# Start-up and RMS-norm rework: reciprocal square root on GpSimd, norm weights folded into one Vector pass, norm-1 weight row broadcast through PSUM, reordered prologue

A Trainium2 kernel in Tile, reviewed for correctness before it was run.

## The reference

~~~python
import math
import jax, jax.numpy as jnp
from jax import lax
import numpy as np
D_MODEL = 1024
BATCH = 1
SEQ = 512
DEPTH = 1
ATTN_HEADS = 8
ATTN_HEAD_DIM = 64
ATTN_QK = ATTN_HEADS * 2 * ATTN_HEAD_DIM
ATTN_V = ATTN_HEADS * 2 * ATTN_HEAD_DIM
Q_BLOCK = 128
REL_BUCKETS = 32
REL_MAX_DIST = 128
SSM_EXPAND = 2
SSM_INNER = SSM_EXPAND * D_MODEL
SSM_HEAD_DIM = 64
SSM_HEADS = SSM_INNER // SSM_HEAD_DIM
SSM_GROUPS = 8
SSM_HEADS_PER_GROUP = SSM_HEADS // SSM_GROUPS
SSM_STATE = 128
SSM_CONV = 4
SSM_CHUNK = 128
SSM_CONV_DIM = SSM_INNER + 2 * SSM_GROUPS * SSM_STATE
FFN_DIM = ((8 * D_MODEL // 3 + 127) // 128) * 128
FFN_CONV = 3
N_BRANCHES = 2
IN_PROJ_SIZES = (ATTN_QK, ATTN_QK, ATTN_V, SSM_INNER, SSM_CONV_DIM, 2 * SSM_HEADS, N_BRANCHES * D_MODEL)
IN_PROJ_DIM = 2 * ATTN_QK + ATTN_V + SSM_INNER + SSM_CONV_DIM + 2 * SSM_HEADS + N_BRANCHES * D_MODEL
RMS_EPS = 1e-6
kernel_name = "hybrid_diffattn_bissd_convglu"
def rms_norm(x, w):
    xf = x.astype(jnp.float32)
    y = xf * lax.rsqrt(jnp.mean(xf * xf, axis=-1, keepdims=True) + RMS_EPS)
    return (y * w.astype(jnp.float32)).astype(x.dtype)
def split_columns(t, sizes):
    idx = np.cumsum(np.array(sizes[:-1])).tolist()
    return jnp.split(t, idx, axis=-1)
def dwconv_centred(u, w, b):
    width = w.shape[0]
    out = lax.conv_general_dilated(
        u, w[:, None, :].astype(u.dtype), window_strides=(1,),
        padding=[(width // 2, width - 1 - width // 2)],
        dimension_numbers=('NWC', 'WIO', 'NWC'), feature_group_count=u.shape[-1])
    return out + b.astype(u.dtype)
def t5_bucket(rel):
    half = REL_BUCKETS // 2
    max_exact = half // 2
    bucket = jnp.where(rel > 0, half, 0)
    n = jnp.abs(rel)
    nf = jnp.maximum(n, 1).astype(jnp.float32)
    large = max_exact + (jnp.log(nf / max_exact) / math.log(REL_MAX_DIST / max_exact)
                         * (half - max_exact)).astype(jnp.int32)
    large = jnp.minimum(large, half - 1)
    return bucket + jnp.where(n < max_exact, n, large)
def diff_attention(q, k, v, q_norm_w, k_norm_w, rel_bias, lam, lambda_init, subln_w):
    b, s, _ = q.shape
    q = rms_norm(q.reshape(b, s, ATTN_HEADS, 2, ATTN_HEAD_DIM), q_norm_w) * (ATTN_HEAD_DIM ** -0.5)
    k = rms_norm(k.reshape(b, s, ATTN_HEADS, 2, ATTN_HEAD_DIM), k_norm_w)
    v = v.reshape(b, s, ATTN_HEADS, 2 * ATTN_HEAD_DIM)
    nblk = s // Q_BLOCK
    q_blocks = jnp.moveaxis(q.reshape(b, nblk, Q_BLOCK, ATTN_HEADS, 2, ATTN_HEAD_DIM), 1, 0)
    kpos = jnp.arange(s, dtype=jnp.int32)
    table = rel_bias.astype(jnp.float32)
    def block(args):
        qb, start = args
        logits = jnp.einsum('bqhmd,bkhmd->bmhqk', qb, k, preferred_element_type=jnp.float32)
        qpos = start + jnp.arange(Q_BLOCK, dtype=jnp.int32)
        bias = table[t5_bucket(kpos[None, :] - qpos[:, None])]
        logits = logits + jnp.transpose(bias, (2, 0, 1))[None, None]
        p = jax.nn.softmax(logits, axis=-1)
        a = p[:, 0] - lam * p[:, 1]
        return jnp.einsum('bhqk,bkhe->bqhe', a.astype(v.dtype), v)
    starts = jnp.arange(nblk, dtype=jnp.int32) * Q_BLOCK
    o = lax.map(block, (q_blocks, starts))
    o = jnp.moveaxis(o, 0, 1).reshape(b, s, ATTN_HEADS, 2 * ATTN_HEAD_DIM)
    o = rms_norm(o, subln_w) * (1.0 - lambda_init)
    return o.reshape(b, s, ATTN_V)
def ssd_scan(xs, dt, a, bm, cm):
    b, s = xs.shape[:2]
    nc = s // SSM_CHUNK
    da = dt * a
    xdt = xs * dt[..., None]
    def to_chunks(t):
        return jnp.moveaxis(t.reshape(b, nc, SSM_CHUNK, *t.shape[2:]), 1, 0)
    mask = jnp.tril(jnp.ones((SSM_CHUNK, SSM_CHUNK), dtype=bool))[None, :, :, None, None]
    def step(state, inp):
        xc, dac, bc, cc = inp
        acs = jnp.cumsum(dac, axis=1)
        seg = acs[:, :, None] - acs[:, None, :]
        decay = jnp.exp(jnp.where(mask, seg, -jnp.inf))
        cb = jnp.einsum('blgn,bsgn->bgls', cc, bc)
        y = jnp.einsum('bgls,blsgr,bsgrp->blgrp', cb, decay, xc)
        y = y + jnp.einsum('blgn,bgrpn,blgr->blgrp', cc, state, jnp.exp(acs))
        to_end = jnp.exp(acs[:, -1:] - acs)
        state = state * jnp.exp(acs[:, -1])[..., None, None] + jnp.einsum('blgn,blgr,blgrp->bgrpn', bc, to_end, xc)
        return state, y
    init = jnp.zeros((b, SSM_GROUPS, SSM_HEADS_PER_GROUP, SSM_HEAD_DIM, SSM_STATE), jnp.float32)
    _, y = lax.scan(step, init, (to_chunks(xdt), to_chunks(da), to_chunks(bm), to_chunks(cm)))
    return jnp.moveaxis(y, 0, 1).reshape(xs.shape)
def bi_ssd(z, xbc, dt_raw, conv_w, conv_b, dt_bias_f, a_log_f, dt_bias_b, a_log_b, d_skip, norm_w):
    b, s, _ = z.shape
    gr = (SSM_GROUPS, SSM_HEADS_PER_GROUP)
    xbc = jax.nn.silu(dwconv_centred(xbc, conv_w, conv_b))
    xs, bm, cm = split_columns(xbc, (SSM_INNER, SSM_GROUPS * SSM_STATE, SSM_GROUPS * SSM_STATE))
    xs = xs.reshape(b, s, *gr, SSM_HEAD_DIM).astype(jnp.float32)
    bm = bm.reshape(b, s, SSM_GROUPS, SSM_STATE).astype(jnp.float32)
    cm = cm.reshape(b, s, SSM_GROUPS, SSM_STATE).astype(jnp.float32)
    dt_raw = dt_raw.astype(jnp.float32)
    dt_f = jax.nn.softplus(dt_raw[..., :SSM_HEADS] + dt_bias_f.astype(jnp.float32)).reshape(b, s, *gr)
    dt_b = jax.nn.softplus(dt_raw[..., SSM_HEADS:] + dt_bias_b.astype(jnp.float32)).reshape(b, s, *gr)
    a_f = -jnp.exp(a_log_f.astype(jnp.float32)).reshape(gr)
    a_b = -jnp.exp(a_log_b.astype(jnp.float32)).reshape(gr)
    y_f = ssd_scan(xs, dt_f, a_f, bm, cm)
    y_b = jnp.flip(ssd_scan(jnp.flip(xs, 1), jnp.flip(dt_b, 1), a_b, jnp.flip(bm, 1), jnp.flip(cm, 1)), 1)
    y = y_f + y_b + d_skip.astype(jnp.float32).reshape(gr)[..., None] * xs
    y = y.reshape(b, s, SSM_INNER) * jax.nn.silu(z.astype(jnp.float32))
    y = rms_norm(y.reshape(b, s, SSM_GROUPS, SSM_INNER // SSM_GROUPS), norm_w.reshape(SSM_GROUPS, -1))
    return y.reshape(b, s, SSM_INNER).astype(z.dtype)
def conv_glu(h, w_up, conv_w, conv_b, w_down):
    u = dwconv_centred(h @ w_up, conv_w, conv_b)
    gate, val = jnp.split(u, 2, axis=-1)
    return (jax.nn.silu(gate) * val) @ w_down
def setup_inputs(seed: int = 0) -> dict:
    key = jax.random.key(seed)
    ks = jax.random.split(key, 32)
    f32 = jnp.float32
    L = DEPTH
    def nrm(k, shape, scale):
        return jax.random.normal(k, shape, f32) * scale
    def gain(k, shape):
        return 1.0 + 0.02 * jax.random.normal(k, shape, f32)
    def dt_bias(k):
        u = jax.random.uniform(k, (L, SSM_HEADS), f32)
        dt = jnp.exp(u * (math.log(0.1) - math.log(0.001)) + math.log(0.001))
        return dt + jnp.log(-jnp.expm1(-dt))
    def a_log(k):
        return jnp.log(jax.random.uniform(k, (L, SSM_HEADS), f32, 1.0, 16.0))
    return {
        "x": jax.random.normal(ks[0], (BATCH, SEQ, D_MODEL), f32),
        "norm1_w": gain(ks[1], (L, D_MODEL)),
        "w_in": nrm(ks[2], (L, D_MODEL, IN_PROJ_DIM), D_MODEL ** -0.5),
        "q_norm_w": gain(ks[3], (L, ATTN_HEAD_DIM)),
        "k_norm_w": gain(ks[4], (L, ATTN_HEAD_DIM)),
        "rel_bias": nrm(ks[5], (REL_BUCKETS, ATTN_HEADS), 0.5),
        "lambda_q1": nrm(ks[6], (L, ATTN_HEAD_DIM), 0.1),
        "lambda_k1": nrm(ks[7], (L, ATTN_HEAD_DIM), 0.1),
        "lambda_q2": nrm(ks[8], (L, ATTN_HEAD_DIM), 0.1),
        "lambda_k2": nrm(ks[9], (L, ATTN_HEAD_DIM), 0.1),
        "subln_w": gain(ks[10], (L, 2 * ATTN_HEAD_DIM)),
        "w_attn_out": nrm(ks[11], (L, ATTN_V, D_MODEL), ATTN_V ** -0.5),
        "ssm_conv_w": nrm(ks[12], (L, SSM_CONV, SSM_CONV_DIM), SSM_CONV ** -0.5),
        "ssm_conv_b": nrm(ks[13], (L, SSM_CONV_DIM), 0.01),
        "dt_bias_f": dt_bias(ks[14]),
        "a_log_f": a_log(ks[15]),
        "dt_bias_b": dt_bias(ks[16]),
        "a_log_b": a_log(ks[17]),
        "d_skip": gain(ks[18], (L, SSM_HEADS)),
        "ssm_norm_w": gain(ks[19], (L, SSM_INNER)),
        "w_ssm_out": nrm(ks[20], (L, SSM_INNER, D_MODEL), SSM_INNER ** -0.5),
        "w_out": nrm(ks[21], (L, D_MODEL, D_MODEL), D_MODEL ** -0.5),
        "norm2_w": gain(ks[22], (L, D_MODEL)),
        "w_ffn_up": nrm(ks[23], (L, D_MODEL, 2 * FFN_DIM), D_MODEL ** -0.5),
        "ffn_conv_w": nrm(ks[24], (L, FFN_CONV, 2 * FFN_DIM), FFN_CONV ** -0.5),
        "ffn_conv_b": nrm(ks[25], (L, 2 * FFN_DIM), 0.01),
        "w_ffn_down": nrm(ks[26], (L, FFN_DIM, D_MODEL), FFN_DIM ** -0.5),
    }
def reference(x, norm1_w, w_in, q_norm_w, k_norm_w, rel_bias, lambda_q1, lambda_k1, lambda_q2, lambda_k2,
              subln_w, w_attn_out, ssm_conv_w, ssm_conv_b, dt_bias_f, a_log_f, dt_bias_b, a_log_b, d_skip,
              ssm_norm_w, w_ssm_out, w_out, norm2_w, w_ffn_up, ffn_conv_w, ffn_conv_b, w_ffn_down):
    for layer in range(DEPTH):
        lambda_init = 0.8 - 0.6 * math.exp(-0.3 * layer)
        h = rms_norm(x, norm1_w[layer])
        proj = h @ w_in[layer]
        q, k, v, z, xbc, dt_raw, gate_logits = split_columns(proj, IN_PROJ_SIZES)
        lam = (jnp.exp(jnp.sum(lambda_q1[layer].astype(jnp.float32) * lambda_k1[layer].astype(jnp.float32)))
               - jnp.exp(jnp.sum(lambda_q2[layer].astype(jnp.float32) * lambda_k2[layer].astype(jnp.float32)))
               + lambda_init)
        attn = diff_attention(q, k, v, q_norm_w[layer], k_norm_w[layer], rel_bias, lam, lambda_init,
                              subln_w[layer]) @ w_attn_out[layer]
        ssd = bi_ssd(z, xbc, dt_raw, ssm_conv_w[layer], ssm_conv_b[layer], dt_bias_f[layer], a_log_f[layer],
                     dt_bias_b[layer], a_log_b[layer], d_skip[layer], ssm_norm_w[layer]) @ w_ssm_out[layer]
        gate_attn, gate_ssd = jnp.split(gate_logits, N_BRANCHES, axis=-1)
        mixed = jax.nn.sigmoid(gate_attn) * attn + jax.nn.sigmoid(gate_ssd) * ssd
        x = x + mixed @ w_out[layer]
        x = x + conv_glu(rms_norm(x, norm2_w[layer]), w_ffn_up[layer], ffn_conv_w[layer], ffn_conv_b[layer],
                         w_ffn_down[layer])
    return x
_drawn_inputs = setup_inputs
def setup_inputs(seed=0):
    import zlib
    import numpy as np
    out = dict(_drawn_inputs(seed))
    spreads = {}
    factors = {'q_norm_w': 6.171,
     'k_norm_w': 7.848,
     'lambda_q1': 5.342,
     'lambda_k2': 8.0,
     'subln_w': 6.313,
     'ssm_conv_b': 7.442,
     'd_skip': 8.0,
     'ssm_norm_w': 5.791,
     'norm2_w': 4.326,
     'ffn_conv_b': 8.0}
    for name, (base, spread) in spreads.items():
        noise = np.random.default_rng([zlib.crc32(name.encode()), seed]).standard_normal(out[name].shape)
        drawn = base * np.exp(spread * noise) if base else spread * noise
        out[name] = __import__('jax').numpy.asarray(drawn.astype(out[name].dtype))
    for name, factor in factors.items():
        out[name] = (out[name] * factor).astype(out[name].dtype)
    return out
~~~

## The kernel before

This version passed the check below.

Parts that the change does not touch are left out, as marked.

~~~python
from contextlib import ExitStack
import concourse.bass as bass
import concourse.tile as tile
from concourse import mybir
from concourse.masks import make_identity
from concourse._compat import with_exitstack
F32 = mybir.dt.float32
F32R = mybir.dt.float32r
I32 = mybir.dt.int32
AF = mybir.ActivationFunctionType
ALU = mybir.AluOpType
AX = mybir.AxisListType
ADD, SUB, MUL, MAX, MIN = ALU.add, ALU.subtract, ALU.mult, ALU.max, ALU.min
P = 128
T = 512
D = 1024
NT = T // P
KD = D // P
HEADS = 8
GROUPS = 8
GH = 4
FFN = 2816
NF = FFN // P
EPS = 1e-6
LAMBDA_INIT = 0.2
CW = 256
HW = 512
C_Q, C_K, C_V, C_Z, C_X, C_B, C_C, C_DT, C_GA, C_GS = (
    0, 1024, 2048, 3072, 5120, 7168, 8192, 9216, 9280, 10304)
O_CW = 0
O_CB = O_CW + 4 * 32
O_SN = O_CB + 32
O_FW = O_SN + 16
O_FB = O_FW + 3 * 2 * NF
O_QN = O_FB + 2 * NF
O_KN = O_QN + 1
O_SUB = O_KN + 1
N_PP = O_SUB + 1
@with_exitstack
def hybrid_block_kernel(ctx: ExitStack, tc, x, w_in, w_attn, w_ssm, w_out, w_up, w_down,
                        pp_d, nw_d, rows_d, hd_d, relb_d, onehot_d, out, dbg=None):
    nc = tc.nc
    PS = bass.MemoryType.PSUM
    def pool(name, side="left", **kw):
        return tc.tile_pool(name=name, bufs=1, side=side, **kw)
    cpool = ctx.enter_context(pool("consts"))
    wpool = ctx.enter_context(pool("weights"))
    yopool = ctx.enter_context(pool("yo"))
    dram = ctx.enter_context(tc.tile_pool(name="dram", bufs=1, space=bass.MemoryType.DRAM))
    psum = ctx.enter_context(tc.tile_pool(name="psum", bufs=1, space=PS))
    hstack = ExitStack()
    hpool = hstack.enter_context(pool("hbig"))
    V, A, G, PE, SY = nc.vector, nc.scalar, nc.gpsimd, nc.tensor, nc.sync
    uid = [0]
    def nm(s):
        uid[0] += 1
        return f"{s}_{uid[0]}"
    def f(ap):
        return ap.bitcast(F32)
    BANKS = {"mm": 3, "lg": 2, "ta": 1, "av": 1, "tq": 1}
    def bank(tag):
        return psum.tile([P, 512], F32, tag=tag, bufs=BANKS[tag], name=nm(tag))
    ident = cpool.tile([P, P], F32, name="ident")
    make_identity(nc, ident)
    pp = cpool.tile([P, N_PP], F32, name="pp")
    small = cpool
    def rstd_of(ssq, k, n):
        v = small.tile([P, k], F32, tag=f"rsv{k}", bufs=2, name=nm("rsv"))
        y = small.tile([P, k], F32, tag=f"rsy{k}", bufs=3, name=nm("rsy"))
        t = small.tile([P, k], F32, tag=f"rst{k}", bufs=2, name=nm("rst"))
        V.tensor_scalar(v, ssq, 1.0 / n, EPS, MUL, ADD)
        V.tensor_scalar(y.bitcast(I32), v.bitcast(I32), -0.5, float(0x5F3759DF), MUL, ADD)
        V.tensor_scalar(v, v, -0.5, None, MUL)
        if k == 1:
            for _ in range(3):
                V.tensor_scalar(t, v, y, y, MUL, MUL)
                V.tensor_scalar(y, t, 1.5, y, ADD, MUL)
            return y
        for _ in range(3):
            V.tensor_tensor(t, y, y, MUL)
            V.tensor_tensor(t, t, v, MUL)
            V.scalar_tensor_tensor(y, t, 1.5, y, ADD, MUL)
        return y
    def wtile(tag, shape, dt, bufs):
        t = wpool.tile([P, 4 * CW], dt, tag=tag, bufs=bufs, name=nm(tag))
        n = shape[0] * shape[1]
        return t[:, :n].rearrange("p (k c) -> p k c", c=shape[1])
    def load_raw(srcs, k0, nk):
        raw = wtile("raw", (nk, sum(s.shape[-1] for s in srcs)), F32, 3)
        c0 = 0
        for s in srcs:
            n = s.shape[-1]
            SY.dma_start(raw[:, :, c0:c0 + n], s[:, k0:k0 + nk, :])
            c0 += n
        return raw
    class RowChunk:
        def __init__(self, srcs, nk=KD, cw=CW, share=()):
            hk = 4 * CW // cw
            self.hk, self.parts = hk, []
            for k0 in range(0, nk, hk):
                n = min(hk, nk - k0)
                raw = load_raw(srcs, k0, n)
                hi, lo = wtile("whi", (n, cw), F32R, 3), wtile("wlo", (n, cw), F32R, 3)
                A.copy(hi, raw)
                (G if k0 in share else V).tensor_tensor(lo, raw, f(hi), SUB)
                self.parts.append((hi, lo))
        def h(self, kt):
# ... lines 108 to 125 left out
    def wview(w):
        return w.rearrange("(kt p) c -> p kt c", p=P)
    w_in_v, w_attn_v, w_ssm_v, w_out_v, w_up_v, w_down_v = map(
        wview, (w_in, w_attn, w_ssm, w_out, w_up, w_down))
    def wcols(v, c0, n=CW):
        return v[:, :, c0:c0 + n]
    class Split:
# ... lines 133 to 136 left out
        def l(self, kt, t0=0, n=T):
            return self.lo[kt // self.per][:, kt % self.per, t0:t0 + n]
    def mm3(ps, lhi, llo, rhi, rlo, first, last):
        PE.matmul(ps, lhsT=lhi, rhs=rhi, start=first, stop=False)
        PE.matmul(ps, lhsT=lhi, rhs=rlo, start=False, stop=False)
        PE.matmul(ps, lhsT=llo, rhs=rhi, start=False, stop=last)
    def feat(w, j, act, nk=KD, k0=0):
        return last_of(feat_steps(w, j, act, nk, k0))
    def feat_steps(w, j, act, nk=KD, k0=0):
        ps = bank("mm")
        for kt in range(nk):
            mm3(ps, w.h(j, kt), w.l(j, kt), act.h(k0 + kt), act.l(k0 + kt), kt == 0, kt == nk - 1)
            yield 0.64
        return ps
    def feat2(w, j, act, nk=KD):
        ps = bank("mm")
        for t0, n in ((0, T - P), (T - P, P)):
            for kt in range(nk):
                mm3(ps[:, t0:t0 + n], w.h(j, kt), w.l(j, kt), act.h(kt, t0, n), act.l(kt, t0, n),
                    kt == 0, kt == nk - 1)
        return ps
    def token(w, act, tb, nk=KD):
        return last_of(token_steps(w, act, tb, nk))
    def token_steps(w, act, tb, nk=KD):
        ps = bank("mm")[:, :CW]
        for kt in range(nk):
            mm3(ps, act.h(kt, tb * P, P), act.l(kt, tb * P, P), w.h(kt), w.l(kt), kt == 0, kt == nk - 1)
            yield 0.32
        return ps
    def mk_h():
        return hpool.tile([P, 4, T], F32R, tag="h", bufs=4, name=nm("h"))
    def mk_yo():
        return yopool.tile([P, 2, T], F32R, tag="yo", bufs=8, name=nm("yo"))
    def mk_yb(tag="yb"):
        return yopool.tile([P, 2, T], F32, tag=tag, bufs={"yb": 4, "yo": 8}[tag], name=nm("yb"))
    def norm_transpose(xw, rstd, dst, tb, shared=False):
        for q in range(2):
            c = slice(q * 512, (q + 1) * 512)
            if shared and q:
                A.activation(xw[:, c], xw[:, c], AF.Copy, scale=rstd)
            else:
                V.tensor_scalar(xw[:, c], xw[:, c], rstd, None, MUL)
            ps = bank(("tq", "ta")[q])
            for i in range(4):
                PE.transpose(ps[:, i * P:(i + 1) * P], xw[:, (4 * q + i) * P:(4 * q + i + 1) * P], ident)
            per = dst.per
            for b in range(4 // per):
                kt = 4 * q + b * per
                src = ps[:, b * per * P:(b + 1) * per * P].rearrange("p (k t) -> p k t", t=P)
                hi = dst.hi[kt // per][:, kt % per:kt % per + per, tb * P:(tb + 1) * P]
                lo = dst.lo[kt // per][:, kt % per:kt % per + per, tb * P:(tb + 1) * P]
                A.copy(hi, src)
                V.tensor_tensor(lo, src, f(hi), SUB)
    HALVES = (slice(0, 512), slice(512, 1024))
    def run(gen):
        for _ in gen:
            pass
    def last_of(gen):
        while True:
            try:
                next(gen)
            except StopIteration as e:
                return e.value
    def weave(main, fill, ratio):
        owed = 0.0
        for _ in main:
            owed += ratio
            while owed >= 1.0:
                owed -= 1.0
                next(fill, None)
        run(fill)
    def chain(*gens):
        for g in gens:
            yield from g
    def wide(tag="yb"):
        return mk_yb(tag).rearrange("p a t -> p (a t)")
    warm = cpool.tile([P, 1], F32, name="warm")
    G.memset(warm, 0.0)
    A.activation(warm, warm, AF.Exp)
    hT = Split([mk_h(), mk_h()], [mk_h(), mk_h()], 4)
    xt = [wide() for _ in range(NT)]
    n1row = wide("yo")
    tabD = dram.tile([HEADS, 1024], F32, name="tabD")
    SY.dma_start(xt[0], x[0:P, :])
    SY.dma_start(n1row, nw_d[0:1, :].to_broadcast([P, D]))
    def norm1(tb):
        sq = wide("yo")
        ss = small.tile([P, 1], F32, tag="ss", bufs=2, name=nm("ss"))
        A.activation(sq, xt[tb], AF.Square, accum_out=ss)
        for c in HALVES:
            G.tensor_tensor(xt[tb][:, c], xt[tb][:, c], n1row[:, c], MUL)
        norm_transpose(xt[tb], rstd_of(ss, 1, D), hT, tb, shared=tb > 0)
    def col(i):
        return pp[:, i:i + 1]
    rows = cpool.tile([P, 4 * 64 + 32], F32, name="rows")
    nlam = cpool.tile([P, 1], F32, name="nlam")
    acsD = dram.tile([GROUPS, NT, 2, GH, P], F32, name="acsD")
    mixD = dram.tile([KD, P, T], F32, name="mixD")
    dtk = cpool.tile([P, NT, 64], F32, name="dtk")
    acs = cpool.tile([P, NT, 64], F32, name="acs")
    eacs = cpool.tile([P, NT, 64], F32, name="eacs")
    elast = cpool.tile([P, NT, 64], F32, name="elast")
    wst = cpool.tile([P, NT, 64], F32, name="wst")
    hd = cpool.tile([64, 2], F32, name="hd")
    na = cpool.tile([64, 1], F32, name="na")
    def table(sp):
        def big():
            return sp.tile([P, NT, CW], F32, tag="v", bufs=2, name=nm("tab")).rearrange("p t c -> p (t c)")
        oh, tb_sb = big()[:32], big()[:HEADS]
        SY.dma_start(oh, onehot_d)
        rb = sp.tile([32, HEADS], F32, name="rb")
        SY.dma_start(rb, relb_d)
        for q in range(2):
            ps = bank("av")
            PE.matmul(ps[:HEADS, :], lhsT=rb, rhs=oh[:, q * 512:(q + 1) * 512], start=True, stop=True)
            A.copy(tb_sb[:, q * 512:(q + 1) * 512], ps[:HEADS, :])
        SY.dma_start(tabD, tb_sb)
    def parameters(sp):
        SY.dma_start(pp, pp_d)
        SY.dma_start(rows, rows_d.to_broadcast([P, 4 * 64 + 32]))
        SY.dma_start(hd, hd_d)
        pr = sp.tile([P, 2, 64], F32, name="pr")
        lv = rows[:, 0:256].rearrange("p (a b d) -> p a b d", a=2, b=2)
        G.tensor_tensor(pr, lv[:, :, 0, :], lv[:, :, 1, :], MUL)
        ls = sp.tile([P, 2], F32, name="ls")
# ... lines 262 to 271 left out
        G.tensor_scalar(pp[:, O_SUB:O_SUB + 1], pp[:, O_SUB:O_SUB + 1], 1.0 - LAMBDA_INIT, None, MUL)
    def sigmoid_of(dst, ps):
        A.activation(dst, ps, AF.Tanh, scale=0.5)
        G.tensor_scalar(dst, dst, 0.5, 0.5, MUL, ADD)
    o_hi, o_lo = [], []
    gate_a = [None] * 4
    def dt_part(ap):
        wdt = ColChunk([wcols(w_in_v, C_DT, CW)])
        ps = yield from feat_steps(wdt, 0, hT)
        big = [ap.tile([P, NT, CW], F32, tag="qk", bufs=4, name=nm("dt")).rearrange("p t c -> p (t c)")
               for _ in range(3)]
# ... lines 283 to 285 left out
        A.activation(u, xx, AF.Abs)
        A.activation(u, u, AF.Exp, scale=-1.0)
        V.tensor_scalar(t, u, 2.0, None, ADD)
        for c in range(NT):
# ... lines 290 to 308 left out
        for d in range(2):
            for g in range(GROUPS):
                r0 = d * 32 + g * GH
                SY.dma_start(acsD[g, :, d].rearrange("c h l -> h c l"),
                             acf[r0:r0 + GH].rearrange("h (c l) -> h c l", l=P))
        yield None
        for src, dst in ((dtf, dtk), (acf, acs)):
            ps = bank("tq")
            for c in range(NT):
                PE.transpose(ps[:, c * 64:(c + 1) * 64], src[:, c * P:(c + 1) * P], ident[:64, :64])
            V.tensor_copy(dst.rearrange("p c h -> p (c h)"), ps[:, :256])
        A.activation(eacs, acs, AF.Exp)
        sel = halves[5][:, :2 * P].rearrange("p (d l) -> p d l", d=2)
# ... lines 322 to 325 left out
        yield None
        ps = bank("tq")
        psv = ps[:, :256].rearrange("p (c h) -> p c h", h=64)
        for d in range(2):
            for c in range(NT):
                PE.matmul(psv[:, c, d * 32:(d + 1) * 32], lhsT=sel[:, d, :], rhs=acs[:, c, d * 32:(d + 1) * 32],
                          start=True, stop=True)
        A.activation(elast, psv, AF.Exp)
        V.tensor_tensor(wst, psv, acs, SUB)
# ... lines 335 to 337 left out
    with pool("attn", side="right", reuse_waits="tile") as ap:
        pairs, v_done = {}, set()
        def project(hp, w=None):
            ssq = ap.tile([P, 2, 16], F32, tag="ssq", bufs=2, name=nm("ssq"))
            qk = []
            for i, c0 in enumerate((C_Q, C_K)):
                if i or w is None:
                    w = RowChunk([wcols(w_in_v, c0 + hp * CW)])
                qt = ap.tile([P, NT, CW], F32, tag="qk", bufs=4, name=nm("qk"))
                qk.append(qt)
                for tb in range(NT):
                    ps = yield from token_steps(w, hT, tb)
                    A.copy(qt[:, tb, :], ps)
                    sq = ap.tile([P, CW], F32, tag="sq", bufs=2, name=nm("sq"))
# ... lines 352 to 359 left out
            vt = ap.tile([P, NT, CW], F32, tag="v", bufs=2, name=nm("v"))
# ... lines 361 to 366 left out
        def head_prep(h, i, parts):
# ... lines 368 to 372 left out
            hi = ap.tile([P, T], F32R, tag="qkh", bufs=4, name=nm("qkh"))
            lo = ap.tile([P, T], F32R, tag="qkl", bufs=4, name=nm("qkl"))
# ... lines 375 to 379 left out
        def head_start(h):
            bias = ap.tile([P, 896], F32, tag="bias", bufs=2, name=nm("bias"))
            SY.dma_start(bias, bass.AP(tensor=tabD.tensor, offset=tabD.offset + h * 1024, ap=[[1, P], [1, 896]]))
            osb = ap.tile([P, NT, P], F32, tag="osb", bufs=2, name=nm("osb"))
            oss = ap.tile([P, NT], F32, tag="oss", bufs=2, name=nm("oss"))
            return bias, [], osb, oss
        probs, attT = {}, {}
        def qk_softmax(h, qb, state):
            bias, ((qh, ql), (kh, kl)), _, _ = state
            mx, nmx, sm, rs = (ap.tile([P, 2], F32, tag=t, bufs=6, name=nm(t)) for t in ("mx", "nmx", "smx", "rs"))
# ... lines 390 to 396 left out
            for m in range(2):
                ps = lgs[m]
                lg = ap.tile([P, T], F32, tag="lg", bufs=10, name=nm("lg"))
                V.tensor_tensor_reduce(lg, ps, bias[:, qb * P:qb * P + T], 1.0, -3.0e38, ADD, MAX, mx[:, m:m + 1])
                pe.append(lg)
            V.tensor_scalar(nmx, mx, -1.0, None, MUL)
            for m in range(2):
                A.activation(pe[m], pe[m], AF.Exp, bias=nmx[:, m:m + 1], accum_out=sm[:, m:m + 1])
            V.reciprocal(rs, sm)
            V.tensor_tensor(rs[:, 1:2], rs[:, 1:2], nlam, MUL)
            A.activation(pe[1], pe[1], AF.Copy, scale=rs[:, 1:2])
            V.scalar_tensor_tensor(pe[0], pe[0], rs[:, 0:1], pe[1], MUL, ADD)
            probs[h, qb] = pe[0]
        def prob_transpose(h, qb):
            ps = bank("ta")
            for kb in range(NT):
                PE.transpose(ps[:, kb * P:(kb + 1) * P], probs[h, qb][:, kb * P:(kb + 1) * P], ident)
            attT[h, qb] = at = ap.tile([P, T], F32, tag="at", bufs=2, name=nm("at"))
            A.copy(at, ps)
        def times_v(h, qb, state):
            _, _, osb, oss = state
            vt, hh, at = pairs[h // 2][1], h % 2, attT[h, qb]
            po = bank("av")[:, :P]
            for kb in range(NT):
                PE.matmul(po, lhsT=at[:, kb * P:(kb + 1) * P], rhs=vt[:, kb, hh * P:(hh + 1) * P],
                          start=(kb == 0), stop=(kb == NT - 1))
            V.tensor_copy(osb[:, qb, :], po)
            sq = ap.tile([P, P], F32, tag="osq", bufs=2, name=nm("osq"))
            A.activation(sq, po, AF.Square, accum_out=oss[:, qb:qb + 1])
        def head_end(h, state):
            _, _, osb, oss = state
            hh = h % 2
            if hh == 0:
                o_hi.append(mk_yo())
                o_lo.append(mk_yo())
            r = rstd_of(oss, NT, P)
            V.tensor_tensor(osb, osb, r.unsqueeze(2).broadcast_to([P, NT, P]), MUL)
            ps = bank("tq")
            for tb in range(NT):
                PE.transpose(ps[:, tb * P:(tb + 1) * P], osb[:, tb, :], ident)
            hi, lo = o_hi[-1][:, hh, ::-1], o_lo[-1][:, hh, ::-1]
            A.activation(hi, ps, AF.Copy, scale=col(O_SUB))
            V.scalar_tensor_tensor(lo, ps, col(O_SUB), f(hi), MUL, SUB)
        def attend(fill):
            STAGES = {"av": 0.86, "tr": 0.43, "qk": 1.28, "end": 0.43, "prep": 0.43}
            NEVER, SLOT = 1.0e9, 1.5
            states, done, normed, clock = {}, {}, {0: 1.0}, 0.0
            nxt = dict.fromkeys(STAGES, 0)
            def after(stage, i, lag):
                return 0.0 if i < 0 else done[stage, i] + lag if (stage, i) in done else NEVER
            def when(stage):
                i = nxt[stage]
# ... lines 449 to 454 left out
                if stage == "end":
                    if i == HEADS:
                        return NEVER
                    return max(after("av", NT * i + NT - 1, 7.5), after("prep", nxt["prep"] - 1, SLOT))
                if i == HEADS * NT:
                    return NEVER
# ... lines 461 to 464 left out
                if i // (2 * NT) not in v_done:
                    return NEVER
                return max(after("tr", i, 4.2), after("av", i - 1, 1.2))
            def emit(stage):
                i = nxt[stage]
# ... lines 470 to 476 left out
                elif stage == "tr":
                    prob_transpose(h, qb)
                elif stage == "av":
                    times_v(h, qb, states[h])
                else:
                    head_end(i, states[i])
                nxt[stage] += 1
            while nxt["end"] < HEADS:
# ... lines 485 to 493 left out
                step = next(fill, None)
                clock = min(ready.values()) if step is None else clock + step
            run(fill)
        def dt_mixed(fill, dt, lag):
            owed = lag
            for step in fill:
                yield step
                owed += step
                if owed < lag:
                    continue
                owed = 0.0
                for step in dt:
                    if step is None:
                        break
                    yield step
            run(dt)
        def gate_attn():
            for cb in range(4):
                w = ColChunk([wcols(w_in_v, C_GA + cb * CW)])
                gate_a[cb] = mk_yb()
                for j in range(2):
                    ps = yield from feat_steps(w, j, hT)
                    sigmoid_of(gate_a[cb][:, j, :], ps)
                    yield 0.0
        table(ap)
        norm1(0)
        first = project(0, RowChunk([wcols(w_in_v, C_Q)], share=(0, 4)))
        for tb in range(1, NT):
            SY.dma_start(xt[tb], x[tb * P:(tb + 1) * P, :])
        for tb in range(1, NT):
            norm1(tb)
        run(first)
        parameters(ap)
        with tc.manual_schedule(engines={mybir.EngineType.PE}):
            attend(chain(project(1), project(2), project(3), dt_mixed(gate_attn(), dt_part(ap), 26.0)))
    def attn_out():
        oT = Split(o_hi, o_lo, 2)
        for cb in range(4):
            w = ColChunk([wcols(w_attn_v, cb * CW)])
            for j in range(2):
                ps = feat(w, j, oT)
                g = gate_a[cb][:, j, :]
                V.tensor_tensor(g, ps, g, MUL)
                SY.dma_start(mixD[2 * cb + j], g)
                yield
    y_hi, y_lo = [], []
    S_acc, gate_s = [None] * 4, [None] * 4
    with pool("ssd", side="right", reuse_waits="tile") as ap:
        ctxs = {}
        def conv_silu(ps, ct, tag, bufs):
            a = ap.tile([P, T], F32, tag=tag, bufs=bufs, name=nm(tag))
            A.activation(a, ps, AF.Identity, bias=col(O_CB + ct), scale=col(O_CW + 2 * 32 + ct))
            V.scalar_tensor_tensor(a[:, 1:], ps[:, :T - 1], col(O_CW + 32 + ct), a[:, 1:], MUL, ADD)
            V.scalar_tensor_tensor(a[:, 2:], ps[:, :T - 2], col(O_CW + ct), a[:, 2:], MUL, ADD)
            V.scalar_tensor_tensor(a[:, :T - 1], ps[:, 1:], col(O_CW + 3 * 32 + ct), a[:, :T - 1], MUL, ADD)
            th = ap.tile([P, T], F32, tag="th", bufs=2, name=nm("th"))
            A.activation(th, a, AF.Tanh)
            V.scalar_tensor_tensor(a, th, 1.0, a, ADD, MUL)
            return a
        def ssd_prep(g):
            w = ColChunk([wcols(w_in_v, C_B + g * P, P), wcols(w_in_v, C_C + g * P, P)])
            BT = conv_silu(feat(w, 0, hT), 16 + g, "bc", 4)
            yield
            CT = conv_silu(feat(w, 1, hT), 24 + g, "bc", 4)
            yield
            btok = ap.tile([P, NT, P], F32, tag="btok", bufs=2, name=nm("btok"))
            ps = bank("tq")
            for c in range(NT):
                PE.transpose(ps[:, c * P:(c + 1) * P], BT[:, c * P:(c + 1) * P], ident)
            A.copy(btok.rearrange("p c n -> p (c n)"), ps)
            cb = ap.tile([P, NT, P], F32, tag="cb", bufs=2, name=nm("cb"))
            ps = bank("ta")
            for c in range(NT):
                PE.matmul(ps[:, c * P:(c + 1) * P], lhsT=BT[:, c * P:(c + 1) * P], rhs=CT[:, c * P:(c + 1) * P],
                          start=True, stop=True)
            A.copy(cb.rearrange("p c l -> p (c l)"), ps)
            w = ColChunk([wcols(w_in_v, C_X + g * CW)])
            xf = []
            for j in range(2):
                xf.append(conv_silu(feat(w, j, hT), 2 * g + j, "xf", 2))
                yield
            xtok = ap.tile([P, NT, CW], F32, tag="xtok", bufs=2, name=nm("xtok"))
            for c2 in range(2):
                ps = bank("tq")
                for ci in range(2):
                    for j in range(2):
                        c = 2 * c2 + ci
                        PE.transpose(ps[:, (2 * ci + j) * P:(2 * ci + j + 1) * P], xf[j][:, c * P:(c + 1) * P], ident)
                A.copy(xtok[:, 2 * c2:2 * c2 + 2, :].rearrange("p c n -> p (c n)"), ps)
            w = RowChunk([wcols(w_in_v, C_Z + g * CW)])
            sz = ap.tile([P, NT, CW], F32, tag="sz", bufs=2, name=nm("sz"))
            for tb in range(NT):
                ps = token(w, hT, tb)
                A.activation(sz[:, tb, :], ps, AF.Tanh, scale=0.5)
                V.scalar_tensor_tensor(sz[:, tb, :], sz[:, tb, :], 1.0, ps, ADD, MUL)
                if tb % 2:
                    yield
            ctxs[g] = (CT, btok, cb, xtok, sz)
        def ssd_group(g):
            CT, btok, cb, xtok, sz = ctxs[g]
            h0 = g * GH
            S = ap.tile([P, 6, CW], F32, tag="S", bufs=1, name=nm("S"))
# ... lines 596 to 599 left out
            def contribution(c, dirs):
                xw = ap.tile([P, 2, CW], F32, tag="xw", bufs=2, name=nm("xw"))
                for i, d in enumerate(dirs):
                    G.tensor_tensor(heads(xw[:, i, :]), heads(xtok[:, c, :]),
                                    hv(wst, c, d).unsqueeze(2).broadcast_to([P, GH, 64]), MUL)
                ps = bank("av")
                n = len(dirs) * CW
                PE.matmul(ps[:, :n], lhsT=btok[:, c, :], rhs=xw.rearrange("p d q -> p (d q)")[:, :n],
                          start=True, stop=True)
                return ps
            def carry(dst, prev, c, d, ps):
                e = hv(elast, c, d)
                for h in range(GH):
                    s = slice(h * 64, (h + 1) * 64)
                    V.scalar_tensor_tensor(dst[:, s], prev[:, s], e[:, h:h + 1], ps[:, s], MUL, ADD)
            ps = contribution(0, (0,))
            A.copy(S[:, 1, :], ps[:, :CW])
# ... lines 617 to 629 left out
            yz = ap.tile([P, NT, CW], F32, tag="yz", bufs=2, name=nm("yz"))
            yss = ap.tile([P, NT], F32, tag="yss", bufs=2, name=nm("yss"))
            for c in range(NT):
                E = ap.tile([P, 2, GH, P], F32, tag="E", bufs=2, name=nm("E"))
                SY.dma_start(E.rearrange("p d h l -> p (d h l)"),
                             acsD[g, c].rearrange("(o d) h l -> o (d h l)", o=1).to_broadcast([P, 2 * GH * P]))
                for d, sgn in ((0, 1), (1, -1)):
                    G.affine_select(out=E[:, d], in_=E[:, d], pattern=[[0, GH], [sgn, P]], compare_op=ALU.is_ge,
# ... lines 638 to 641 left out
                W = ap.tile([P, GH, P], F32, tag="W", bufs=2, name=nm("W"))
# ... lines 643 to 648 left out
                G.tensor_tensor(heads(y), heads(xtok[:, c, :]),
                                rows[:, 256 + h0:256 + h0 + GH].unsqueeze(2).broadcast_to([P, GH, 64]), MUL)
                py = bank("lg")[:, :CW]
                for h in range(GH):
                    s = slice(h * 64, (h + 1) * 64)
                    PE.matmul(py[:, s], lhsT=W[:, h, :], rhs=xtok[:, c, s], start=True, stop=True)
                pi = bank("lg")
                i0, dirs = ((0, (1,)), (1, (0, 1)), (3, (0, 1)), (5, (0,)))[c]
                n = len(dirs) * CW
                PE.matmul(pi[:, :n], lhsT=CT[:, c * P:(c + 1) * P],
                          rhs=S[:, i0:i0 + len(dirs), :].rearrange("p d q -> p (d q)"), start=True, stop=True)
                V.tensor_tensor(y, y, py, ADD)
                for i, d in enumerate(dirs):
# ... lines 662 to 667 left out
                sq = ap.tile([P, CW], F32, tag="ysq", bufs=1, name=nm("ysq"))
                A.activation(sq, y, AF.Square, accum_out=yss[:, c:c + 1])
                yield
            r = rstd_of(yss, NT, CW)
            V.tensor_tensor(yz, yz, r.unsqueeze(2).broadcast_to([P, NT, CW]), MUL)
            hi, lo = mk_yo(), mk_yo()
            for j in range(2):
                ps = bank("tq")
                for c in range(NT):
                    PE.transpose(ps[:, c * P:(c + 1) * P], yz[:, c, j * P:(j + 1) * P], ident)
                w = col(O_SN + 2 * g + j)
                A.activation(hi[:, j, :], ps, AF.Copy, scale=w)
                V.scalar_tensor_tensor(lo[:, j, :], ps, w, f(hi[:, j, :]), MUL, SUB)
            y_hi.append(hi)
            y_lo.append(lo)
        def ssm_out(q, finish=None):
            act = Split(y_hi[2 * q:2 * q + 2], y_lo[2 * q:2 * q + 2], 2)
            for cb in range(4):
# ... lines 686 to 688 left out
                for j in range(2):
# ... lines 690 to 693 left out
                    elif finish:
                        finish(2 * cb + j, s, ps)
                    else:
                        V.tensor_tensor(s, ps, s, ADD)
                yield
        def gate_ssd():
            for cb in range(4):
                w = ColChunk([wcols(w_in_v, C_GS + cb * CW)])
                gate_s[cb] = mk_yb("yo")
                for j in range(2):
                    sigmoid_of(gate_s[cb][:, j, :], feat(w, j, hT))
                    yield
        first = ssd_prep(0)
        next(first)
        next(first)
        weave(attn_out(), first, 0.5)
        for g in range(GROUPS):
            fill = [ssd_prep(g + 1)] if g + 1 < GROUPS else [gate_ssd()]
            n = 6 if g + 1 < GROUPS else 8
            if g >= 2 and g % 2 == 0:
                fill.append(ssm_out(g // 2 - 1))
                n += 4
            weave(ssd_group(g), chain(*fill), n / 5)
        mixed = Split([mk_h(), mk_h()], [mk_h(), mk_h()], 4)
        def base(kt):
            m = ap.tile([P, T], F32, tag="th", bufs=2, name=nm("mixa"))
            SY.dma_start(m, mixD[kt])
            s, g = S_acc[kt // 2][:, kt % 2, :], gate_s[kt // 2][:, kt % 2, :]
            V.tensor_tensor(s, s, g, MUL)
# ... lines 723 to 732 left out
        run(ssm_out(3, finish))
    x2 = [wide() for _ in range(NT)]
    with pool("norm2", side="right", reuse_waits="tile") as sp:
        wo = []
        for hf in range(2):
            for k0 in range(0, KD, 2):
                raw = load_raw([wcols(w_out_v, hf * HW, HW)], k0, 2)
                hi = sp.tile([P, 2, HW], F32R, name=nm("woh"))
                lo = sp.tile([P, 2, HW], F32R, name=nm("wol"))
                A.copy(hi, raw)
                V.tensor_tensor(lo, raw, f(hi), SUB)
                wo.append((hi, lo))
        n2row = sp.tile([P, D], F32, name="n2row")
        SY.dma_start(n2row, nw_d[1:2, :].to_broadcast([P, D]))
        for tb in range(NT):
            SY.dma_start(x2[tb], x[tb * P:(tb + 1) * P, :])
        h2 = Split([mk_yo() for _ in range(4)], [mk_yo() for _ in range(4)], 2)
        for tb in range(NT):
            ss2 = small.tile([P, 2], F32, tag="ss2", bufs=2, name=nm("ss2"))
            sq = sp.tile([P, D], F32, tag="sq", bufs=2, name=nm("sq"))
            for hf in range(2):
                ps = bank("mm")
                for kt in range(KD):
                    hi, lo = wo[4 * hf + kt // 2]
                    mm3(ps, mixed.h(kt, tb * P, P), mixed.l(kt, tb * P, P), hi[:, kt % 2, :], lo[:, kt % 2, :],
                        kt == 0, kt == KD - 1)
                c = HALVES[hf]
                V.tensor_tensor(x2[tb][:, c], ps, x2[tb][:, c], ADD)
                A.activation(sq[:, c], x2[tb][:, c], AF.Square, accum_out=ss2[:, hf:hf + 1])
            ss = small.tile([P, 1], F32, tag="ss", bufs=2, name=nm("ss"))
            V.tensor_tensor(ss, ss2[:, 0:1], ss2[:, 1:2], ADD)
            for c in HALVES:
                G.tensor_tensor(sq[:, c], x2[tb][:, c], n2row[:, c], MUL)
            norm_transpose(sq, rstd_of(ss, 1, D), h2, tb)
    hstack.close()
    apool = ctx.enter_context(pool("act", reuse_waits="tile"))
    fpool = ctx.enter_context(pool("ffn", side="right", reuse_waits="tile"))
    def mk_act():
        return apool.tile([P, 2, T], F32R, tag="act", bufs=NF, name=nm("act"))
    act = Split([mk_act() for _ in range(NF // 2)], [mk_act() for _ in range(NF // 2)], 2)
    def conv3(ps, ct, tag):
        a = fpool.tile([P, T], F32, tag=tag, bufs=2, name=nm(tag))
        A.activation(a, ps, AF.Identity, bias=col(O_FB + ct), scale=col(O_FW + 2 * NF + ct))
        V.scalar_tensor_tensor(a[:, 1:], ps[:, :T - 1], col(O_FW + ct), a[:, 1:], MUL, ADD)
        V.scalar_tensor_tensor(a[:, :T - 1], ps[:, 1:], col(O_FW + 4 * NF + ct), a[:, :T - 1], MUL, ADD)
        return a
    for cb in range(NF // 2):
        wg = ColChunk([wcols(w_up_v, cb * CW)])
        gates = []
        for j in range(2):
            a = conv3((feat2 if cb == j == 0 else feat)(wg, j, h2), 2 * cb + j, "ga")
            th = fpool.tile([P, T], F32, tag="th", bufs=2, name=nm("th"))
            A.activation(th, a, AF.Tanh)
            V.scalar_tensor_tensor(a, th, 1.0, a, ADD, MUL)
            gates.append(a)
        wu = ColChunk([wcols(w_up_v, FFN + cb * CW)])
        for j in range(2):
            kt = 2 * cb + j
            a = conv3(feat(wu, j, h2), NF + kt, "va")
            V.tensor_tensor(a, a, gates[j], MUL)
            A.copy(act.h(kt), a)
            V.tensor_tensor(act.l(kt), a, f(act.h(kt)), SUB)
    banks = ("mm", "mm", "mm", "lg", "lg", "ta", "av", "tq")
    for hf in range(2):
        c0 = hf * HW
        pso = [bank(banks[4 * hf + tb]) for tb in range(NT)]
        for kt0 in range(0, NF, 2):
            wd = RowChunk([w_down_v[:, kt0:kt0 + 2, c0:c0 + HW]], 2, HW)
            for tb in range(NT):
                for kt in range(kt0, kt0 + 2):
                    mm3(pso[tb], act.h(kt, tb * P, P), act.l(kt, tb * P, P),
                        wd.h(kt - kt0), wd.l(kt - kt0), kt == 0, kt == NF - 1)
        for tb in range(NT):
            for c in (slice(c0, c0 + CW), slice(c0 + CW, c0 + HW)):
                V.tensor_tensor(x2[tb][:, c], pso[tb][:, c.start - c0:c.stop - c0], x2[tb][:, c], ADD)
                SY.dma_start(out[tb * P:(tb + 1) * P, c], x2[tb][:, c])
def _one_hot_buckets():
    import math
# ... lines 811 to 840 left out
def _build(arrays):
    import concourse.bacc as _bacc
    nc = _bacc.Bacc("TRN2", target_bir_lowering=False, num_devices=1)
    args = [nc.dram_tensor(n, a.shape, mybir.dt.from_np(a.dtype), kind="ExternalInput").ap()
            for n, a in arrays.items()]
    o = nc.dram_tensor("out_dram", (T, D), F32, kind="ExternalOutput").ap()
    with tile.TileContext(nc, schedule_with_timeline_sim=True) as tc:
        hybrid_block_kernel(tc, *args, o)
    return nc
# ... lines 850 to 857 left out
~~~

## The change

The change shortens the path from kernel launch to the first projection matmul. The Newton iteration for the reciprocal square root on the Vector engine becomes two GpSimd instructions using `ALU.pow`. The two multiplies of each norm, by weight and by rstd, become one `scalar_tensor_tensor`. The norm-1 weight row arrives as a single 4 KiB row and a ones-matmul spreads it into two PSUM banks. Dummy transposes warm the tensor engine, and the relative-bias table moves behind the first projection because attention needs it only later.

~~~diff
--- before.py
+++ after.py
@@ -63,24 +63,15 @@
     ident = cpool.tile([P, P], F32, name="ident")
     make_identity(nc, ident)
     pp = cpool.tile([P, N_PP], F32, name="pp")
     small = cpool
+    half_neg = cpool.tile([P, 16], F32, name="half_neg")
+    G.memset(half_neg, -0.5)
     def rstd_of(ssq, k, n):
         v = small.tile([P, k], F32, tag=f"rsv{k}", bufs=2, name=nm("rsv"))
         y = small.tile([P, k], F32, tag=f"rsy{k}", bufs=3, name=nm("rsy"))
-        t = small.tile([P, k], F32, tag=f"rst{k}", bufs=2, name=nm("rst"))
-        V.tensor_scalar(v, ssq, 1.0 / n, EPS, MUL, ADD)
-        V.tensor_scalar(y.bitcast(I32), v.bitcast(I32), -0.5, float(0x5F3759DF), MUL, ADD)
-        V.tensor_scalar(v, v, -0.5, None, MUL)
-        if k == 1:
-            for _ in range(3):
-                V.tensor_scalar(t, v, y, y, MUL, MUL)
-                V.tensor_scalar(y, t, 1.5, y, ADD, MUL)
-            return y
-        for _ in range(3):
-            V.tensor_tensor(t, y, y, MUL)
-            V.tensor_tensor(t, t, v, MUL)
-            V.scalar_tensor_tensor(y, t, 1.5, y, ADD, MUL)
+        G.tensor_scalar(v, ssq, 1.0 / n, EPS, MUL, ADD)
+        G.tensor_tensor(y, v, half_neg[:, :k], ALU.pow)
         return y
     def wtile(tag, shape, dt, bufs):
         t = wpool.tile([P, 4 * CW], dt, tag=tag, bufs=bufs, name=nm(tag))
         n = shape[0] * shape[1]
@@ -168,15 +159,12 @@
     def mk_yo():
         return yopool.tile([P, 2, T], F32R, tag="yo", bufs=8, name=nm("yo"))
     def mk_yb(tag="yb"):
         return yopool.tile([P, 2, T], F32, tag=tag, bufs={"yb": 4, "yo": 8}[tag], name=nm("yb"))
-    def norm_transpose(xw, rstd, dst, tb, shared=False):
+    def norm_transpose(xw, xsrc, rstd, nrow, dst, tb):
         for q in range(2):
             c = slice(q * 512, (q + 1) * 512)
-            if shared and q:
-                A.activation(xw[:, c], xw[:, c], AF.Copy, scale=rstd)
-            else:
-                V.tensor_scalar(xw[:, c], xw[:, c], rstd, None, MUL)
+            V.scalar_tensor_tensor(xw[:, c], xsrc[:, c], rstd, nrow[q], MUL, MUL)
             ps = bank(("tq", "ta")[q])
             for i in range(4):
                 PE.transpose(ps[:, i * P:(i + 1) * P], xw[:, (4 * q + i) * P:(4 * q + i + 1) * P], ident)
             per = dst.per
@@ -214,19 +202,33 @@
     G.memset(warm, 0.0)
     A.activation(warm, warm, AF.Exp)
     hT = Split([mk_h(), mk_h()], [mk_h(), mk_h()], 4)
     xt = [wide() for _ in range(NT)]
-    n1row = wide("yo")
     tabD = dram.tile([HEADS, 1024], F32, name="tabD")
     SY.dma_start(xt[0], x[0:P, :])
-    SY.dma_start(n1row, nw_d[0:1, :].to_broadcast([P, D]))
+    n1r = wide("yo")[0:1]
+    SY.dma_start(n1r, nw_d[0:1, :])
+    for _ in range(6):
+        ps = bank("av")
+        for i in range(4):
+            PE.transpose(ps[:, i * P:(i + 1) * P], ident, ident)
+    one1 = cpool.tile([1, P], F32, name="one1")
+    G.memset(one1, 1.0)
+    n1row = [bank("lg") for _ in range(2)]
+    for q in range(2):
+        PE.matmul(n1row[q], lhsT=one1, rhs=n1r[:, q * 512:(q + 1) * 512], start=True, stop=True)
     def norm1(tb):
         sq = wide("yo")
         ss = small.tile([P, 1], F32, tag="ss", bufs=2, name=nm("ss"))
-        A.activation(sq, xt[tb], AF.Square, accum_out=ss)
-        for c in HALVES:
-            G.tensor_tensor(xt[tb][:, c], xt[tb][:, c], n1row[:, c], MUL)
-        norm_transpose(xt[tb], rstd_of(ss, 1, D), hT, tb, shared=tb > 0)
+        if tb == 0:
+            s2 = small.tile([P, 2], F32, tag="ss2", bufs=2, name=nm("ss2"))
+            A.activation(sq[:, HALVES[0]], xt[0][:, HALVES[0]], AF.Square, accum_out=s2[:, 0:1])
+            V.tensor_tensor_reduce(sq[:, HALVES[1]], xt[0][:, HALVES[1]], xt[0][:, HALVES[1]], 1.0, 0.0,
+                                   MUL, ADD, s2[:, 1:2])
+            G.tensor_tensor(ss, s2[:, 0:1], s2[:, 1:2], ADD)
+        else:
+            A.activation(sq, xt[tb], AF.Square, accum_out=ss)
+        norm_transpose(xt[tb], xt[tb], rstd_of(ss, 1, D), n1row, hT, tb)
     def col(i):
         return pp[:, i:i + 1]
     rows = cpool.tile([P, 4 * 64 + 32], F32, name="rows")
     nlam = cpool.tile([P, 1], F32, name="nlam")
@@ -514,16 +516,16 @@
                 for j in range(2):
                     ps = yield from feat_steps(w, j, hT)
                     sigmoid_of(gate_a[cb][:, j, :], ps)
                     yield 0.0
-        table(ap)
         norm1(0)
-        first = project(0, RowChunk([wcols(w_in_v, C_Q)], share=(0, 4)))
+        first = project(0, RowChunk([wcols(w_in_v, C_Q)], share=(0,)))
         for tb in range(1, NT):
             SY.dma_start(xt[tb], x[tb * P:(tb + 1) * P, :])
         for tb in range(1, NT):
             norm1(tb)
         run(first)
+        table(ap)
         parameters(ap)
         with tc.manual_schedule(engines={mybir.EngineType.PE}):
             attend(chain(project(1), project(2), project(3), dt_mixed(gate_attn(), dt_part(ap), 26.0)))
     def attn_out():
@@ -760,11 +762,9 @@
                 V.tensor_tensor(x2[tb][:, c], ps, x2[tb][:, c], ADD)
                 A.activation(sq[:, c], x2[tb][:, c], AF.Square, accum_out=ss2[:, hf:hf + 1])
             ss = small.tile([P, 1], F32, tag="ss", bufs=2, name=nm("ss"))
             V.tensor_tensor(ss, ss2[:, 0:1], ss2[:, 1:2], ADD)
-            for c in HALVES:
-                G.tensor_tensor(sq[:, c], x2[tb][:, c], n2row[:, c], MUL)
-            norm_transpose(sq, rstd_of(ss, 1, D), h2, tb)
+            norm_transpose(sq, x2[tb], rstd_of(ss, 1, D), [n2row[:, c] for c in HALVES], h2, tb)
     hstack.close()
     apool = ctx.enter_context(pool("act", reuse_waits="tile"))
     fpool = ctx.enter_context(pool("ffn", side="right", reuse_waits="tile"))
     def mk_act():
~~~

## The check

The check is the build for the chip, then a run in the instruction-level simulator with its race detector on. The run must end, and the outputs must be finite and agree with the reference within bounds. The ways it can end:

A. it passes
B. a data race: two accesses to the same memory (SBUF, PSUM or DRAM) that nothing orders, a PSUM bank conflict among them
C. a semaphore race: a wait that different increments can meet, or an increment or clear that is not ordered with a wait and can change what the wait sees
D. deadlock or hang: instructions wait on each other for ever, whether the build finds the cycle, the simulator stops, or the run times out
E. NaN or inf turns up in an output or on the way
F. wrong values: finite, but they differ from the reference by more than the check allows
G. a read of memory that was never written or still holds another tile's data, or an access out of bounds
H. the build refuses the kernel: no space, an operand or instruction that the hardware rules do not allow, or a check of the builder such as low-precision accumulation
I. the chip stops the program with an error

## The review, before the run

**Slots of tag "v" in the attention pool (least trusted).** `table` takes two tiles from this tag: `oh, tb_sb = big()[:32], big()[:HEADS]`, where `big` is `sp.tile([P, NT, CW], F32, tag="v", bufs=2, ...)`. `project` takes a third: `vt = ap.tile([P, NT, CW], F32, tag="v", bufs=2, ...)`.

Before the change, `table(ap)` ran first. Its two tiles had both slots to themselves and were released before `vt` was written. Now `run(first)` exhausts `project(0)` before `table(ap)`. First writes within a tag keep code order, so the sequence is `vt` of pair 0, then `oh`, then `tb_sb`.

1. `vt` of pair 0 holds one slot. Its last readers are the `times_v` matmuls of heads 0 and 1.
2. `oh` takes the second slot with its DMA. Its last reader is the q=1 matmul of the table loop.
3. `tb_sb` is first written by `A.copy(tb_sb[:, 0:512], ps)` at q=0, and it needs a third slot.

Can `oh` be released first? The q=1 matmul writes a new `bank("av")`, and `BANKS` gives `"av": 1`. That bank stays held by the q=0 tile until the q=0 copy reads it. The q=0 copy waits for the `tb_sb` slot, so `oh` cannot be released.

Can `vt` be released first? `times_v` needs `attT`, which needs `probs`. Those need `bias`, which is loaded from `tabD`, and `tabD` is written by `SY.dma_start(tabD, tb_sb)`. That also waits for `tb_sb`.

Both exits close on themselves. With three live tiles, two slots and one "av" bank, no order of the ready work helps. A second "av" bank would have let q=1 run and free `oh`; there is none. The slot allocator should report this at build.

**The "lg" banks.** `n1row` holds both from the ones-matmuls until the fourth `norm1`. The next "lg" user shown is `qk_softmax`, later in program order. There is no cycle here.

**Warm-up transposes.** Six "av" tiles are written from `ident` and never read. Each is released after its writes, and `ident` is initialised by `make_identity`. This is safe.

**Broadcast matmul.** `one1` is [1,128] and each half of `n1r` is [1,512]. Each output is 512 fp32 columns, one full bank, with `start=True, stop=True`. The shapes and accumulation flags are right.

**`norm_transpose`.** The Vector instruction has one PSUM tensor input (`nrow[q]`), one SBUF tensor input and a [P,1] scalar. The Trainium skill's PSUM page allows a single PSUM tensor input per Vector instruction, so this is legal. The in-place write over `xt[tb]` is elementwise. In norm 2, `sq` is overwritten after its `Square` pass and both inputs are in SBUF.

**`rstd_of`.** All visible sums (`ss`, `oss`, `yss`) are in SBUF, so GpSimd may read them. `half_neg` has 16 columns. The visible `k` values are 1 and 4, and `ssq` of [P,2,16] suggests 16 for the hidden call. `v` is positive because of `EPS`, so the power is finite. Whether the builder accepts `pow` on GpSimd is not shown, which leaves some risk for H.

**First norm's split sum.** The `tensor_tensor_reduce` arguments follow the order already used in `qk_softmax`, with seed 0.0 and `MUL, ADD`. The halves of `sq` and the columns of `s2` are disjoint. The final add orders on both.

**Space.** The change adds 512 B per partition for `one1` and 64 B for `half_neg`, and it drops the small `rst` tiles. A count of the visible attention-phase tiles comes close to the usable 208 KiB but stays under it.

**Semaphores and races.** Tile generates all waits. The change adds no manual synchronisation and leaves the manual PE schedule around `attend` alone.

Chances: A 4%, B 1%, C 1%, D 84%, E 1%, F 1%, G 1%, H 6%, I 1%.

Forecast: D.

## The result

The version deadlocked.

~~~text
DeadlockException: Deadlock detected!
Tile av_92_637 (needed by I-638, InstMatmult from kernel.py::253) is waiting for a slot of tag 'av' of pool 'psum' (bufs=1); all of that tag's slots are held by av_91_634.
Tile tab_90_630 (needed by I-636, InstTensorCopy from kernel.py::254) is waiting for a slot of tag 'v' of pool 'attn' (bufs=2); all of that tag's slots are held by tab_89_629, v_84_524.
Tile whi_149_893 (needed by I-895, InstTensorCopy from kernel.py::95) is waiting for a slot of tag 'whi' of pool 'weights' (bufs=3); all of that tag's slots are held by whi_146_887, whi_95_663, whi_98_669.
Tile raw_266_1423 (needed by I-1424, InstDMACopy from kernel.py::84) is waiting for a slot of tag 'raw' of pool 'weights' (bufs=3); all of that tag's slots are held by raw_148_891, raw_216_1186, raw_219_1192.
Tile lg_136_825 (needed by I-827, InstMatmult from kernel.py::398) is waiting for a slot of tag 'lg' of pool 'psum' (bufs=2); all of that tag's slots are held by lg_117_754, lg_118_755.
If the tiles on a line above must be live at the same time, raise bufs= for their tag or give some of them another tag.
  line 854, in kernel: nc = _build(arrays)
  line 847, in _build: with tile.TileContext(nc, schedule_with_timeline_sim=True) as tc:
~~~

## The repair

A later version passed the same check. Against the failing version:

~~~diff
--- before.py
+++ after.py
@@ -517,20 +517,20 @@
                     ps = yield from feat_steps(w, j, hT)
                     sigmoid_of(gate_a[cb][:, j, :], ps)
                     yield 0.0
         norm1(0)
         first = project(0, RowChunk([wcols(w_in_v, C_Q)], share=(0,)))
         for tb in range(1, NT):
             SY.dma_start(xt[tb], x[tb * P:(tb + 1) * P, :])
         for tb in range(1, NT):
             norm1(tb)
+        table(ap)
         run(first)
-        table(ap)
         parameters(ap)
         with tc.manual_schedule(engines={mybir.EngineType.PE}):
             attend(chain(project(1), project(2), project(3), dt_mixed(gate_attn(), dt_part(ap), 26.0)))
     def attn_out():
         oT = Split(o_hi, o_lo, 2)
         for cb in range(4):
             w = ColChunk([wcols(w_attn_v, cb * CW)])
             for j in range(2):
                 ps = feat(w, j, oT)
~~~

## Why

The fault is the new place of `table(ap)`. The change moved it from before `norm1(0)` to after `run(first)`, so the table's two scratch tiles now come after the value tile of pair 0 in tag "v".

The tag has `bufs=2`. `table` takes two tiles through `oh, tb_sb = big()[:32], big()[:HEADS]`, and `project` takes one through `vt = ap.tile([P, NT, CW], F32, tag="v", bufs=2, name=nm("v"))`. The name counter identifies them. `v_84` is `vt` of pair 0, since that is the one line shown that calls `nm("v")`. `tab_89` is `oh` and `tab_90` is `tb_sb`. The next two names, `av_91` and `av_92`, are the banks of trips q=0 and q=1 of the table loop.

In code order, with the waits:

1. `v_84` is written in `run(first)` and takes the first slot. It is held until the last `times_v` of heads 0 and 1.
2. `tab_89` takes the second slot. It is held until the matmul of trip q=1 has read it.
3. `av_91` takes the only "av" bank at trip q=0. It is held until the copy of that trip, I-636.
4. I-636 is the first write of `tab_90`. It waits for a "v" slot, held by `tab_89` and `v_84`.
5. I-638, the matmul of trip q=1, comes later in code. It waits for the "av" bank, held by `av_91`.

So I-636 needs I-638 to release `oh`, and I-638 needs I-636 to release the bank. That is a complete cycle, and the tool's first two `Tile` lines name both waits and the tiles that hold the slots.

The other holder cannot leave either. `times_v` reads `attT`, which comes from `probs`, which needs `bias`. `bias` is loaded from `tabD`, and `SY.dma_start(tabD, tb_sb)` cannot run without `tb_sb`.

The lines about "whi", "raw" and "lg" look like consequences. The "lg" tiles named there are PSUM logits whose reader, `V.tensor_tensor_reduce(lg, ps, bias[...], ...)`, needs `bias`. The weight tiles probably back up behind the tensor engine's fixed order inside `tc.manual_schedule`. The repair changes no `bufs` of these tags, yet the version passes.

The repair is one moved line: `table(ap)` now stands before `run(first)`. `project` is a generator, so `first = project(0, ...)` only evaluates the `RowChunk`. Its body, and with it `vt`, starts in `run(first)`. Now `oh` and `tb_sb` take both slots, I-636's counterpart proceeds, the bank passes to q=1, and both tiles are released by work that needs nothing from `vt`. `vt` then waits for a slot that is sure to come free. This removes the cycle; it does not hide it.

The rest of the change stays in the passing version: `ALU.pow` on GpSimd, the folded norm multiply, the PSUM weight row, the warm-up transposes and `share=(0,)`. None of it causes the failure.

Raising tag "v" to 3, giving the table its own tag with two slots, or a second "av" bank would each break the printed two-step cycle. None of these was run. A second "av" bank would have to be taken from another tag, because the counts in `BANKS` already add up to the eight PSUM banks; whether the SBUF space for the other two is available is not settled.

## On a chip

No program reached a chip, because the deadlock was found while the kernel was being built. The code shows a true circular wait with these slots, not an over-strict check, but nothing shown tells what a chip would do if the same order were forced by other means.

## The review in hindsight

The review was right on the letter and the cause. What decided it was counting the first writes of tag "v" in the new order, "`vt` of pair 0, then `oh`, then `tb_sb`", against two slots. It then asked of each holder whether it could leave.

The link through `BANKS` `"av": 1` closed the exit for `oh`, and the chain `times_v`, `attT`, `probs`, `bias`, `tabD`, `tb_sb` closed the exit for `vt`. The tool's first two `Tile` lines name exactly these tiles and that bank.

One weak place is the space paragraph. It says that a count of the visible attention tiles "comes close to the usable 208 KiB but stays under it" and prints no figures, so a reader cannot check it. The forecast of D did not rest on it, and the repaired version, which keeps the same tiles, passed.

## What to carry to other kernels

When a setup step is moved past other code, list every tag it shares with that code and count the live tiles in the new first-write order against `bufs`. For each holder, name the instruction that releases it and check that this instruction does not need the tile that is waiting. Include single-buffered PSUM tags in the chain: here one "av" bank tied the release of a scratch input to the first write of a scratch output. With generators, the tiles inside appear when the generator is run, not when it is created.
